# A change to a kernel

A Trainium2 kernel in raw Bass. Each change is traced through the code before it is run; then its result is given, and at the end why.

## The inputs

From the reference program:

~~~python
D_MODEL = 1024
BATCH = 1
SEQ = 512
DEPTH = 2
BLOCK_Q = 128
EPS = 1e-6
NEG_INF = -1e30
ROPE_THETA = 10000.0
MLA_HEADS = 8
MLA_Q_RANK = 256
MLA_KV_RANK = 128
MLA_NOPE = 64
MLA_ROPE = 32
MLA_QK = MLA_NOPE + MLA_ROPE
MLA_V = 64
SB_HEADS = 8
SB_DIM = 64
SB_WIDTH = SB_HEADS * SB_DIM
FOX_HEADS = 16
FOX_DIM = 64
FOX_WIDTH = FOX_HEADS * FOX_DIM
D_FF = ((8 * D_MODEL // 3 + 255) // 256) * 256
EVEN_IN = MLA_Q_RANK + MLA_KV_RANK + MLA_ROPE + 3 * SB_WIDTH
EVEN_OUT = MLA_HEADS * MLA_V + SB_WIDTH
ODD_IN = 3 * FOX_WIDTH + FOX_HEADS
ODD_OUT = FOX_WIDTH
DEPTH_2 = 1
N_MEM = 256
MLSTM_HEADS = 4
MLSTM_HEAD_DIM = D_MODEL // MLSTM_HEADS
MLSTM_DIM = MLSTM_HEADS * MLSTM_HEAD_DIM
MLSTM_CHUNK = 128
CONV_WIDTH = 4
SGU_GROUPS = 8
SGU_GROUP_DIM = D_MODEL // SGU_GROUPS
SGU_DIM = SGU_GROUPS * SGU_GROUP_DIM
SGU_CHUNK = 128
N_BRANCH = 2
IN_WIDTHS = (2 * MLSTM_DIM, MLSTM_DIM, MLSTM_DIM, MLSTM_HEADS, MLSTM_HEADS, SGU_DIM, SGU_DIM, N_BRANCH * D_MODEL)
def setup_inputs(seed=0):
    out = dict(first_inputs(seed))
    for name, value in second_inputs(seed + 1).items():
        if name != "x":
            out[name + "_2"] = value
    return out
def setup_inputs(seed=0):
    import zlib
    import numpy as np
    out = dict(_drawn_inputs(seed))
    spreads = {}
    factors = {'l0_mla_q_a_norm': 3.482,
     'l0_mla_q_norm': 2.677,
     'l0_mla_k_norm': 2.927,
     'norm_mix_g_2': 4.083,
     'b_gate_2': 8.0,
     'conv_b_2': 35.214,
     'mh_norm_g_2': 8.0,
     'sgu_norm_g_2': 5.923,
     'b_s_2': 5.2,
     'norm_x_g_2': 8.0,
     'norm_mem_g_2': 8.0,
     'norm_moe_g_2': 3.078,
     'b_rg_2': 29.988,
     'b_re_2': 19.912,
     'norm_f_g_2': 7.947}
    for name, (base, spread) in spreads.items():
        noise = np.random.default_rng([zlib.crc32(name.encode()), seed]).standard_normal(out[name].shape)
        drawn = base * np.exp(spread * noise) if base else spread * noise
        out[name] = __import__('jax').numpy.asarray(drawn.astype(out[name].dtype))
    for name, factor in factors.items():
        out[name] = (out[name] * factor).astype(out[name].dtype)
    return out
~~~

## The kernel

This version passes the check below. Parts that the changes do not touch are left out, as marked.

~~~python
from contextlib import ExitStack
import numpy as np
import concourse.bass as bass
from concourse import mybir
F32 = mybir.dt.float32
I32 = mybir.dt.int32
F32R = mybir.dt.float32r
U32 = mybir.dt.uint32
ALU = mybir.AluOpType
ACT = mybir.ActivationFunctionType
AX = mybir.AxisListType.X
P = 128
S = 512
NT = S // P
D = 1024
# ... lines 16 to 20 left out
SLOT = 4096
NS = 3
# ... lines 23 to 42 left out
NE = 32
NGR = 4
# ... lines 45 to 53 stand in the diff
        self.h, self.l, self.high_f = high, low, high.bitcast(F32)
    def __getitem__(self, at):
# ... lines 56 to 58 left out
        self.eng, self.sem, self.n = eng, sem, 0
    def mark(self, ins):
        self.n += 1
        ins.then_inc(self.sem, 1)
# ... lines 63 to 71 left out
def kernel_body(nc, I, out):
# ... lines 73 to 75 left out
    def sb(name, shape, dt=F32):
        return ctx.enter_context(nc.sbuf_tensor(name, shape, dt))
    def sem(name):
        return ctx.enter_context(nc.semaphore(name))
    with ctx:
# ... lines 81 to 86 left out
        ones = sb("ones", [P, P])
# ... lines 88 to 93 left out
        eidx = sb("eidx", [P, NE])
# ... lines 95 to 101 left out
        ffb = sb("ffb", [P, FH])
        bif = sb("bif", [P, 8])
        rbias = sb("rbias", [P, NGR + NE])
        ropec = sb("ropec", [P, NT, HALF])
        ropes = sb("ropes", [P, NT, HALF])
        posi = sb("posi", [P, NT], I32)
# ... lines 108 to 114 stand in the diff
                sb(f"pad{nc.sbuf_base}", [P, words])
        align(2048)
        xT = sb("xT", [P, KD, S])
# ... lines 118 to 144 left out
        ps = ctx.enter_context(nc.psum_tensor("ps", [P, NBANK, BANK], F32))
# ... lines 146 to 186 left out
        m_gxh, m_gxl, m_gt = sem("m_gxh"), sem("m_gxl"), sem("m_gt")
        m_si, m_hb, m_tr, m_hh = sem("m_si"), sem("m_hb"), sem("m_tr"), sem("m_hh")
        m_o, m_st = sem("m_o"), sem("m_st")
# ... lines 190 to 192 left out
        if on(7):
            obuf = nc.dram_tensor("expert_rows", [NROWS, D], F32, kind="Internal").ap()
            xs = nc.dram_tensor("expert_inputs", [NROWS, D], F32, kind="Internal").ap()
# ... lines 196 to 246 left out
        def high(eng, p):
# ... lines 248 to 253 left out
            else:
                eng.activation(w.h, raw, ACT.Copy).then_inc(w_hi, 1)
        def low(dve, p):
            raw, _, w, _ = pieces[p]
            dve.wait_ge(w_hi, p + 1)
            dve.tensor_tensor(w.l, raw, w.high_f, ALU.subtract).then_inc(w_lo, 1)
        class Quarters:
# ... lines 261 to 270 left out
            def low(self, dve, p, q):
                raw, _, w, _ = pieces[p]
                dve.wait_ge(w_hi, p + 1)
                dve.tensor_tensor(w.l[:, q, :], raw[:, q, :], w.high_f[:, q, :],
                                  ALU.subtract).then_inc(*((w_lq, 1) if q < 3 else (w_lo, 1)))
# ... lines 276 to 308 left out
        class Groups:
            def __init__(self, n, who):
# ... lines 311 to 315 left out
                for g, k in enumerate(self.who):
                    base[k] += 1
                    self.freed.append((sems[k], base[k]))
# ... lines 319 to 333 left out
        class Norm:
# ... lines 335 to 342 left out
            def chunk_act(self, act, k):
# ... lines 344 to 347 left out
                act.activation(self.turned.h[:, k, :], xT[:, k, :], ACT.Copy, scale=self.g(k)).then_inc(n_hi, 1)
# ... lines 349 to 475 left out
        def out_stage(src, wts, gain, row=True, before=None, ready=None, low_at=A0 + 4096, low_rows=False):
# ... lines 477 to 486 left out
            def place(g):
# ... lines 488 to 572 left out
        def ffn(norm, before, wg, wu, wd, gain, row=True):
# ... lines 574 to 1024 left out
        def angles_dve(dve, ch):
# ... lines 1026 to 1030 left out
            magic = 1.5 * 2.0 ** 23
# ... lines 1032 to 1071 left out
        if on(1):
# ... lines 1073 to 1215 left out
            def l0_dve(dve, ch):
# ... lines 1217 to 1261 left out
                for j in range(3):
                    dve.wait_ge(h_hi, j + 1)
                    d = cqT[:, j, :]
                    dve.scalar_tensor_tensor(out=d.l, in0=ps[:, gr0.bank(RT + j), :],
                                             scalar=cols2[:, QA + j:QA + j + 1], in1=d.high_f, op0=ALU.mult,
                                             op1=ALU.subtract).then_inc(ev, 1)
# ... lines 1268 to 1289 left out
                for n in range(2 * NT):
                    width = QK if n < NT else NOPE
                    dve.wait_ge(h_sq, n + 1)
                    dve.tensor_reduce(st[:, MH * n:MH * n + MH],
                                      head_sq[:, n % 2, 0:MH * width].rearrange("p (h c) -> p h c", c=width),
                                      AX, ALU.add).then_inc(h_rd, 1)
# ... lines 1296 to 1322 left out
            def l0_po(po, ch):
                norm0.root_po(po)
                po.wait_ge(ssd, ss0 + 1)
                po.tensor_tensor(ss[:, :], ss[:, :], nhalf[:, :].to_broadcast([P, 8]), ALU.pow).then_inc(rsd, 1)
                po.wait_ge(h_sum, 1)
                po.tensor_tensor(st[:, 0:64], st[:, 0:64], nhalf[:, :].to_broadcast([P, 64]), ALU.pow).then_inc(h_inv, 1)
# ... lines 1329 to 1348 left out
            Pb2, PT2, T1 = work(3072, 4, 512), work(5120, 2, 512), work(6144, 4, 512)
# ... lines 1350 to 1385 left out
            def sb_copy(act, u):
                if 0 <= u < U0:
# ... lines 1388 to 1391 left out
                    act.activation(PT2[:, u % 2, 0:L], ps[:, 5, 0:L], ACT.Copy).then_inc(b_pe, 1)
# ... lines 1393 to 1400 left out
            def sb_less(dve, ch, u, scanned):
                if 0 <= u < U0:
                    p = Pb2[:, u % 4, 0:causal(u)]
                    ch.wait(scanned)
                    dve.tensor_tensor(p, sb_bank(u), p, ALU.subtract).then_inc(b_w, 1)
# ... lines 1406 to 1477 left out
        def load_now(name, dst, src):
            s = sem(name)
            late.append((len(stages), dst, src, s))
            return s, 16
        zeroed = sem("zeroed")
        nothing = maskz[:, 0:256].rearrange("p (o c) -> p o c", o=1).to_broadcast([P, 4, 256])
# ... lines 1484 to 1490 stand in the diff
            FW = 65
            PAIR = 4 * NT * FW
# ... lines 1493 to 1514 left out
            rows_in, norm_in = gr, norm
# ... lines 1516 to 1530 left out
            def fp_act(act, ch):
                n = 0
                fsp.start(act)
                for job, R, j in qk_jobs:
# ... lines 1535 to 1537 left out
                    for t in range(NT):
# ... lines 1539 to 1542 left out
                        act.activation(head_rows(R, t, j), job.src(t).rearrange("p (a b c) -> p a b c", b=2, c=64),
                                       ACT.Copy, scale=rx[:, t:t + 1]).then_inc(ea, 1)
# ... lines 1545 to 1558 left out
            def fp_norm(eng, ch, which, R):
                eng.wait_ge(rsd, rs2 + which + 1)
                rows_in.wait_taken(eng, (9, 21)[which])
# ... lines 1562 to 1567 left out
            def fp_dve(dve, ch):
                fsp.start(dve)
                norm_in.sums_dve(dve, rows_in, NG)
                for n in range(16):
# ... lines 1572 to 1579 left out
                    if n == 7:
# ... lines 1581 to 1587 left out
                        rows_in.wait_taken(dve, 13)
# ... lines 1589 to 1591 left out
                for job, c in v_jobs:
# ... lines 1593 to 1595 left out
                    else:
                        rows_in.wait_taken(dve, 22)
                        rows_in.wait_taken(dve, 21)
# ... lines 1599 to 1606 left out
            def fp_po(po, ch):
                norm_in.root_po(po)
                rows_in.wait_taken(po, 3)
                ch.mark(po.memset(FQr[:, :, :, :, 64], 1.0))
                for which, R in enumerate((FQr, FKr)):
# ... lines 1612 to 1614 left out
                    po.tensor_tensor(s_, s_, nhalf[:, :].to_broadcast([P, nn]), ALU.pow).then_inc(rsd, 1)
# ... lines 1616 to 1637 left out
        if on(5):
# ... lines 1639 to 1677 left out
            def mp_act(act, ch):
# ... lines 1679 to 1698 left out
                for c, job in enumerate(vj):
                    msp.before(act, 5 + c)
                    if c:
                        act.wait_ge(i_ct, 1)
                        act.activation(CTm[0:LH, :], ps[0:LH, rows_mix.bank(23), :], ACT.Copy).then_inc(i_ct, 1)
# ... lines 1704 to 1868 left out
            def mg_act(act, ch):
# ... lines 1870 to 1873 left out
                for j, (job, (_, kind, half, _)) in enumerate(zip(gj, spec)):
# ... lines 1875 to 1892 left out
                    if j == GB + 1:
                        for k in range(KD):
                            act.wait_ge(q_mt, k // 2 + 1)
                            act.activation(memT.h[:, k, :], bank2(MEM + k // 2)[:, NM * (k % 2):NM * (k % 2) + NM],
                                           ACT.Copy, scale=gains[:, 8 * G_MEM + k:8 * G_MEM + k + 1]).then_inc(q_mh, 1)
                    for t in range(NT):
# ... lines 1899 to 1907 left out
                        else:
# ... lines 1909 to 1911 left out
                            act.activation(b, job.src(t), kind, scale=rx[:, t:t + 1]).then_inc(mida, 1)
# ... lines 1913 to 1929 left out
            def mg_dve(dve, ch):
# ... lines 1931 to 1933 left out
                dve.tensor_reduce(st[:, 0:16], sqm.rearrange("p t (h c) -> p (t h) c", c=DH), AX, ALU.add).then_inc(q_rd, 1)
                todo = []
                def finish(n, j, t):
                    kind, half, bcol = spec[j][1:]
# ... lines 1938 to 2007 left out
            def mg_po(po, ch):
                po.wait_ge(q_rd, 1)
                ch(po.tensor_scalar(st[:, 0:16], st[:, 0:16], 1.0 / DH, EPS, ALU.mult, ALU.add))
                po.tensor_tensor(st[:, 0:16], st[:, 0:16], nhalf[:, :].to_broadcast([P, 16]), ALU.pow).then_inc(q_rt, 1)
# ... lines 2012 to 2015 left out
                po.tensor_tensor(ss[:, 0:4], ss[:, 0:4], nhalf[:, :].to_broadcast([P, 4]), ALU.pow).then_inc(q_vr, 1)
# ... lines 2017 to 2021 left out
                po.tensor_tensor(ss[:, 4:6], ss[:, 4:6], nhalf[:, :].to_broadcast([P, 2]), ALU.pow).then_inc(q_mr, 1)
# ... lines 2023 to 2060 left out
        if on(7):
            NR, NPB = 5, 4
# ... lines 2063 to 2066 left out
            def early_work(off, *shape):
                return area(PB + 3 * 2 * PIECE, off, *shape)
            raws = ring + [area(0, i * SLOT, SLOT) for i in range(NS, NR)]
            XR = [moe(0, D), moe(3584, D)]
            HS = moe(1024, 512)
            HB = moe(2048, 512)
            HT = moe(2560, 4, P)
            US = moe(3072, 512)
            OB = moe(4608, D)
# ... lines 2076 to 2082 left out
            XT = [pair_of_blocks(actR, i) for i in range(2)]
# ... lines 2084 to 2090 left out
            GO = early_work(2720, NT, NGR)
            rowi, in_last, t8 = st[:, 0:8], st[:, 8:16], st[:, 16:24]
            row_last, gate_last, slot_at = st[:, 24:28], st[:, 28:32], st[:, 32:33]
            KEPT = [maskz[:, :], moe(1536, 512)]
            pick = [moe(5632 + t * P, P) for t in range(3)] + [rank1[:, :]]
            extra = early_work(2752, NE)
# ... lines 2097 to 2104 stand in the diff
            first_rank = early_work(3904, NT, 2)
            rowu = sb("rowu", [P, 2 * NT], U32)
            rowg = sb("rowg", [P, 2 * NT], U32)
            rw = Weights([(kpc(I["w_rg_2"][0]), 0), (kpc(I["w_re_2"][0]), NGR)], KD, P, 1)
            split.w.append(rw)
# ... lines 2110 to 2118 left out
            m_gl, m_gs, m_ul, m_us, m_dn, m_hz = (sem(n) for n in ("m_gl", "m_gs", "m_ul", "m_us", "m_dn", "m_hz"))
# ... lines 2120 to 2122 left out
            def first_of(dve, ch, oh, vals, m, n, tmpv):
                ch(dve.tensor_reduce(m, vals, AX, ALU.max))
                ch(dve.tensor_tensor(oh, vals, b3(m, n), ALU.is_equal))
                ch(dve.tensor_tensor(oh, oh, desc[:, NE - n:NE].rearrange("p (o c) -> p o c", o=1
                                                                          ).to_broadcast([P, NT, n]), ALU.mult))
                ch(dve.tensor_reduce(tmpv, oh, AX, ALU.max))
                ch(dve.tensor_tensor(oh, oh, b3(tmpv, n), ALU.is_equal))
# ... lines 2130 to 2144 stand in the diff
                w = raw_matrix(place_of[p // 4, p % 4 // 2])
                at = 2 * PIECE * (p % NPB)
                h = p % 2
                return w[:, 4 * h:4 * h + 4, :], Pair(*(area(PB, at + o, 4, EF, dt=F32R) for o in (0, PIECE)))
# ... lines 2149 to 2192 left out
            def first_rows_act(act):
                for c in range(2):
                    act.wait_ge(m_fr, c + 1)
                    act.activation(XR[0][:, c * 512:c * 512 + 512], ps[:, 2 + c, :], ACT.Copy).then_inc(m_fe, 1)
            def router_act(act, ch):
                act.activation(identR[:, :], ident[:, :], ACT.Copy).then_inc(m_id, 1)
# ... lines 2199 to 2211 left out
            def router_dve(dve, ch):
                norm.sums_dve(dve, gt, 1)
# ... lines 2214 to 2220 stand in the diff
                    ch.mark(dve.scalar_tensor_tensor(out=LG[:, t, :],
                                                     in0=ps[:, 1, t * (NGR + NE):(t + 1) * (NGR + NE)],
# ... lines 2223 to 2227 left out
                T1 = T32[:, 0:NT, :]
# ... lines 2229 to 2241 left out
                dve.tensor_tensor(s1[:, 5, :], m2, m1, ALU.subtract).then_inc(m_e1, 1)
                split_low(dve, 0)
                dve.wait_ge(m_rk, 1)
                RK = ps[:, 0, 0:P].rearrange("p (t e) -> p t e", t=NT)
                ch(dve.tensor_tensor(first_rank, RK[:, :, 0:2], As[:, 0:NT, 0:2], ALU.mult))
                wide = [P, 2 * NT, BL]
                dve.tensor_tensor(chosen_by_block,
                                  rank1[:, 0:BL].rearrange("p (o s) -> p o s", o=1).to_broadcast(wide),
                                  first_rank.rearrange("p t b -> p (t b)").rearrange("p (a o) -> p a o", o=1
                                                                                    ).to_broadcast(wide),
                                  ALU.is_equal).then_inc(m_sel, 1)
                cnt = ps[:, 0, P:P + NE]
# ... lines 2254 to 2269 stand in the diff
                                              ALU.mult))
                ch.wait()
                ch(dve.tensor_reduce(rowi, T32, AX, ALU.add))
                dve.tensor_copy(rowu[:, :], rowi).then_inc(m_row, 1)
                split_low(dve, 1)
                dve.wait_ge(m_e2, 1)
                ch(dve.tensor_reduce(s1[:, 6, :], T4, AX, ALU.add))
                ch(dve.tensor_scalar(s1[:, 7, :], s1[:, 5, :], 1.0, None, ALU.add))
                ch(dve.tensor_tensor(s1[:, 6, :], s1[:, 6, :], s1[:, 7, :], ALU.mult))
                ch(dve.reciprocal(gate[:, 0, :], s1[:, 6, :]))
# ... lines 2280 to 2286 stand in the diff
                ch(dve.tensor_reduce(val[0:1, 1:1 + NOVER], h1, AX, ALU.add))
                ch(dve.tensor_scalar(val[0:1, 1:1 + NOVER], val[0:1, 1:1 + NOVER], NE - 1.0, None, ALU.min))
                dve.tensor_copy(ft[0:1, :], val[0:1, :]).then_inc(m_done, 1)
            def ex_po(po, ch):
# ... lines 2291 to 2294 left out
                po.wait_ge(zeroed, 16 * len(blocks_to_zero))
# ... lines 2296 to 2301 left out
            def split_high(act, p):
# ... lines 2303 to 2308 left out
                act.activation(w.h, raw, ACT.Copy).then_inc(x_hi, 1)
            def split_low(dve, p):
                raw, w = split_of(p)
# ... lines 2312 to 2317 stand in the diff
                    pe.wait_ge(m_fe, 2)
                for half in range(2):
                    if m:
                        pe.wait_ge(m_gxl, 2 * (m - 1) + half + 1)
                    for j in range(4):
                        t = pe.transpose(ps[:, 2 + half, j * P:j * P + P],
                                         XR[m % 2].rearrange("p (s k) -> p k s", k=KD)[:, 4 * half + j, :], ident[:, :])
                    t.then_inc(m_gt, 1)
            def turned_rows(half, sides):
                return ps[:, 2 + half, :].rearrange("p (k b s) -> p b k s", k=4, b=2)[:, 0:sides]
            def cols_high(act, m, sides=2):
                for half in range(2):
                    act.wait_ge(m_gt, 2 * m + half + 1)
                    act.activation(XT[m % 2][:, 0:sides, 4 * half:4 * half + 4, 0:BL], turned_rows(half, sides),
                                   ACT.Copy).then_inc(m_gxh, 1)
            def cols_low(dve, m, sides=2):
                for half in range(2):
                    dve.wait_ge(m_gxh, 2 * m + half + 1)
                    k = slice(4 * half, 4 * half + 4)
                    dve.tensor_tensor(XT[m % 2][:, 0:sides, k, BL:P], turned_rows(half, sides),
                                      XT[m % 2][:, 0:sides, k, 0:BL].bitcast(F32), ALU.subtract).then_inc(m_gxl, 1)
            def up(pe, n, j, half):
                if half == 0 and n:
                    pe.wait_ge(*((m_gs, n) if j == 0 else (m_us, n)))
                if j == 0:
# ... lines 2343 to 2379 stand in the diff
                    pe.wait_ge(m_hh, n)
                else:
                    pe.wait_ge(m_hz, 1)
                for j in range(4):
                    m = pe.transpose(ps[:, 1, j * P:j * P + P], HB.rearrange("p (s k) -> p k s", k=4)[:, j, :],
                                     ident[:, :])
                m.then_inc(m_tr, 1)
            def turned_copy(act, n):
# ... lines 2388 to 2390 left out
                act.activation(HT, ps[:, 1, :].rearrange("p (k s) -> p k s", k=4), ACT.Copy).then_inc(m_hh, 1)
            def down(pe, n):
                pe.wait_ge(m_hh, n + 1)
                if n:
                    pe.wait_ge(m_o, 2 * n)
# ... lines 2396 to 2401 left out
                                      start=(k == 0), stop=(k == 3))
                m.then_inc(m_dn, 1)
# ... lines 2404 to 2418 stand in the diff
                for j in range(4):
                    m = pe.transpose(ps[:, 0, j * P:j * P + P], xT[:, 4 * c + j, t * P:t * P + P], ident[:, :])
                m.then_inc(y_tr, 1)
            def turned_back(act, i):
                t, c = divmod(i, 2)
                act.wait_ge(y_tr, i + 1)
                act.activation(xT[:, 4 * c:4 * c + 4, t * P:t * P + P],
                               ps[:, 0, :].rearrange("p (k s) -> p k s", k=4), ACT.Copy).then_inc(y_ev, 1)
            def last_rows(dve, ch):
# ... lines 2428 to 2437 stand in the diff
                ch(halves(gate_last))
                ch(dve.tensor_scalar(t8, rowi, -1.0, NROWS - 1.0, ALU.mult, ALU.add))
                ch(dve.tensor_tensor(t8, t8, in_last, ALU.mult))
                ch(dve.tensor_tensor(t8, t8, rowi, ALU.add))
                ch(dve.tensor_copy(rowg[:, :], t8))
# ... lines 2443 to 2445 left out
            def rows_to_all(pe):
                pe.wait_ge(m_lr, 1)
                pe.wait_ge(y_ev, 2 * NT)
                for t in range(NT):
                    m = pe.matmul(ps[:, 0, t * P:t * P + P], ones[:, :], pick[t], start=True, stop=True)
                m.then_inc(m_bc, 1)
            def picks(dve):
                dve.wait_ge(m_bc, 1)
                for t in range(NT):
# ... lines 2455 to 2465 stand in the diff
            def ex_pe(pe, ch):
                router_pe(pe)
# ... lines 2468 to 2478 left out
                for n in range(1, NB):
# ... lines 2480 to 2487 left out
                        turn_back(pe, n - BACK)
                    if n == BACK + 2 * NT:
# ... lines 2490 to 2495 stand in the diff
                def body(q, n):
                    turn_rows(pe, rows_of(n))
                    for j in range(2):
                        for half in range(2):
                            up(pe, n, j, half)
                    turn(pe, n)
                    down(pe, n)
                    pe.wait_ge(m_o, 2 * n + 2)
                over(pe, body)
            def ex_act(act, ch):
# ... lines 2506 to 2526 left out
                for n in range(1, NB):
# ... lines 2528 to 2537 left out
                        split_high(act, p + 2)
                    if more:
# ... lines 2540 to 2550 stand in the diff
                    for i in range(4):
                        split_high(act, 4 * n + i)
                    gate_low(act, n)
                    silu(act, n)
                    up_low(act, n)
                    turned_copy(act, n)
                    store(act, n)
                over(act, body)
            def ex_dve(dve, ch):
# ... lines 2560 to 2568 left out
                dve.memset(HB[BL:P, :], 0.0).then_inc(m_hz, 1)
# ... lines 2570 to 2576 left out
                for n in range(1, NB):
# ... lines 2578 to 2582 left out
                    if n + 1 < NB:
                        gate_sum(dve, n + 1)
                    if p + 2 < main:
# ... lines 2586 to 2591 stand in the diff
                        last_rows(dve, ch)
                    if n == BACK + 2 * NT + 1:
                        picks(dve)
                dve.wait_ge(m_done, 1)
                def body(q, n):
                    cols_low(dve, rows_of(n), 1)
                    for i in range(4):
                        split_low(dve, 4 * n + i)
                    gate_sum(dve, n)
# ... lines 2601 to 2608 stand in the diff
            def tile_of(t):
                return xT[:, :, t * P:t * P + P]
# ... lines 2611 to 2613 left out
            def root_of(po, ch, t):
                po.wait_ge(ssd, ss5 + t + 1)
                v = ss[:, t:t + 1]
                ch(po.tensor_scalar(v, v, 1.0 / D, EPS, ALU.mult, ALU.add))
                po.tensor_tensor(v, v, nhalf[:, :], ALU.pow).then_inc(rsd, 1)
            def fin_po(po, ch):
                po.wait_ge(m_done, 1)
# ... lines 2621 to 2627 stand in the diff
                        po.indirect_dma_start(
# ... lines 2629 to 2634 stand in the diff
            def fin_dve(dve, ch):
                def scaled_out(t):
# ... lines 2637 to 2660 left out
            def fin_act(act, ch):
                for t in range(NT):
# ... lines 2663 to 2665 left out
                    act.activation(in_turn(fsq), tile_of(t), ACT.Square, accum_out=ss[:, t:t + 1]).then_inc(ssd, 1)
            last_x = (xsd, u5)
            last_stage = len(stages)
            def fin_pe(pe, ch):
                pe.wait_ge(m_o, 2 * NB)
# ... lines 2671 to 2677 stand in the diff
        def run(eng, which, chain):
            ch = Chain(eng, chain)
# ... lines 2680 to 2704 left out
        def _(sp):
            def small_rows():
                for dst, src in crows[NROW:]:
                    sp.dma_start(dst, src).then_inc(c_row, 16)
# ... lines 2709 to 2711 left out
            for c, (loads, kt, n, _) in enumerate(chunks):
                if c >= NS:
                    sp.wait_ge(w_lo, chunks[c - NS][3])
                v = ring[c % NS][:, :kt * n].rearrange("p (k c) -> p k c", c=n)
                for src, c0 in loads:
                    with nc.allow_non_contiguous_dma(reason="narrow weights: gates and router"):
                        sp.dma_start(v[:, :, c0:c0 + src.shape[2]], src).then_inc(w_full[c % NS], 16)
# ... lines 2719 to 2724 left out
                if FIRST_ZERO <= c < FIRST_ZERO + len(blocks_to_zero):
                    if c == FIRST_ZERO:
                        sp.wait_ge(c_id, 1)
# ... lines 2728 to 2731 left out
            if on(7):
                def load(i, e):
                    j = order[i][1]
                    src = I[("w1_2", "w3_2", "w2_2")[j]][0, bass.ds(e, 1)].rearrange("o (p k) c -> p (o k) c", p=P)
                    if i >= NR:
                        n, kind = order[i - NR]
                        sp.wait_ge(*((m_dn, n + 1) if kind == 2 else (x_lo, piece(n, kind, 1) + 1)))
                    sp.dma_start(raw_matrix(i), src).then_inc(w_raw[i % NR], 16)
                def load_rows(m, first_row, rows):
                    if m >= 2:
                        sp.wait_ge(m_gt, 2 * (m - 1))
                    sp.dma_start(XR[m % 2][0:rows, :], xs[first_row:first_row + rows, :]).then_inc(m_xr[m % 2], 16)
                sp.wait_ge(w_lo, chunks[-1][3])
                for i in range(NS):
                    load(i, order[i][0])
                sp.wait_ge(mm, rw.m0 + 1)
                for i in range(NS, NR):
                    load(i, order[i][0])
                sp.wait_ge(m_sc, 16 * 2 * NT)
                sp.wait_ge(m_gt, 2)
                load_rows(1, P, P)
                for i in range(NR, 7):
# ... lines 2754 to 2774 stand in the diff
            sp.wait_ge(out_s, 16 * NT)
_INS = [
# ... lines 2777 to 2799 left out
~~~

## The check

Each version is built for the chip and then run in the instruction-level simulator with its race detector on. The run must end, and the outputs must be finite and agree with the reference within bounds. A version can fail by a data race, a semaphore race, a deadlock, NaN or inf, wrong values, a read of memory that it has not written, or a refusal by the build. The simulator fills memory that was never written with NaN and refuses most reads of bytes that still belong to an earlier tile.

## Change 1, to the kernel above

~~~diff
--- before.py
+++ after.py
@@ -45,9 +45,11 @@
 EPG = NE // NGR
 EF = 512
 BL = 64
-NB = NE + 1
+NB = NE
+LAST = NE - 1
+FIXED = 3
 NOVER = 15
-NROWS = 3072
+NROWS = 3200
 START, END = 1, 7
 class Pair:
     def __init__(self, high, low):
@@ -108,7 +110,7 @@
         CS = sb("CS", [P, NT, FH])
         FG = sb("FG", [P, 2, NT, FH])
         st = sb("st", [P, 128])
-        ft = sb("ft", [1, 16], I32)
+        ft = sb("ft", [1, 1 + NOVER + NE], I32)
         def align(to):
             words = -nc.sbuf_base % to // 4
             if words:
@@ -1484,7 +1486,7 @@
         FIRST_ZERO = 10
         blocks_to_zero = []
         if on(7):
-            blocks_to_zero = [(xs, n) for n in range(NROWS // P)] + [(obuf, n) for n in range(NE * BL // P, NROWS // P)]
+            blocks_to_zero = [(xs, n) for n in range(NROWS // P)] + [(obuf, NROWS // P - 1)]
         if on(2):
             norm, split = ffn(norm, split, I["l0_w_gate"], I["l0_w_up"], I["l0_w_down"], G_A1, False)
         if on(3):
@@ -2097,8 +2099,11 @@
             before_e = early_work(2784, NE)
             shift = early_work(2816, NE)
             row0 = early_work(2848, NE)
-            val = early_work(2880, 16)
+            val = early_work(512, 1 + NOVER + NE)
             hits = early_work(2912, NOVER, NE)
+            limit, place, key, swap, moved, rank_of, tie, to_last, is_last = (
+                early_work(576 + NE * i, NE) for i in range(9))
+            top, far = early_work(864, 1), early_work(865, 1)
             xn = moe(1920, NT, D)
             chosen = early_work(3392, NT, P)
             chosen_by_block = early_work(3392, 2 * NT, BL)
@@ -2130,15 +2135,18 @@
             order = [(0, 0), (0, 1)]
             for n in range(NB):
                 order += [(n + 1, 0), (n + 1, 1), (n, 2)] if n + 1 < NB else [(n, 2)]
-            for n in range(NB, NE + NOVER):
+            for n in range(NB, NB + NOVER):
                 order += [(n, j) for j in range(3)]
             place_of = {m: i for i, m in enumerate(order)}
             def piece(n, j, half):
                 return 4 * n + 2 * j + half
+            def block_of(n):
+                return n if n < NB else n + 1
             def rows_of(n):
-                return n // 2 if n < NE else NE // 2 + n - NE
+                return n // 2 if n < NB else NE // 2 + 1 + n - NB
             def side_of(n):
-                return n % 2 if n < NE else 0
+                return n % 2 if n < NB else 0
+            SECOND = NE // 2
             def raw_matrix(i):
                 return raws[i % NR].rearrange("p (k c) -> p k c", c=(EF, EF, D)[order[i][1]])
             def split_of(p):
@@ -2214,7 +2222,12 @@
                 dve.wait_ge(mm, rw.m0 + 1)
                 dve.tensor_copy(LT[0:NGR + NE, :], ps[0:NGR + NE, 0, :]).then_inc(m_lt, 1)
                 ch.mark(dve.memset(As[:, NT, :], 0.0))
-                ch.mark(dve.tensor_scalar(row0, eidx[:, :], float(BL), -1.0, ALU.mult, ALU.add))
+                ch.mark(dve.tensor_scalar(tie, eidx[:, :], float(LAST), 1.0 / BL, ALU.is_equal, ALU.mult))
+                ch.mark(dve.tensor_scalar(is_last, eidx[:, :], float(LAST), -1.0, ALU.is_equal, ALU.mult))
+                ch.mark(dve.tensor_scalar(to_last, eidx[:, :], -1.0, float(LAST), ALU.mult, ALU.add))
+                ch(dve.tensor_scalar(rank_of, eidx[:, :], 1.0, None, ALU.add))
+                ch.mark(dve.scalar_tensor_tensor(out=rank_of, in0=eidx[:, :], scalar=FIXED - 0.5, in1=rank_of,
+                                                 op0=ALU.is_gt, op1=ALU.mult))
                 dve.wait_ge(m_lg, 1)
                 norm.wait_col(dve)
                 for t in range(NT):
@@ -2254,16 +2267,30 @@
                 magic = 1.5 * 2.0 ** 23
                 ch(dve.tensor_scalar(extra, cnt, 1.0 / BL, -1.0 / BL - 0.5 + 0.5 / BL, ALU.mult, ALU.add))
                 ch(dve.tensor_scalar(extra, extra, magic, magic, ALU.add, ALU.max))
+                ch.mark(dve.scalar_tensor_tensor(out=key, in0=extra, scalar=magic, in1=tie,
+                                                 op0=ALU.subtract, op1=ALU.add))
                 ch(dve.tensor_scalar(extra, extra, magic, None, ALU.subtract))
-                ch(dve.tensor_tensor_scan(before_e, ones[:, 0:NE], extra, 0.0, ALU.mult, ALU.add))
+                ch(dve.scalar_tensor_tensor(out=key, in0=key, scalar=1.0, in1=rank_of, op0=ALU.min, op1=ALU.mult))
+                ch(dve.tensor_reduce(top, key, AX, ALU.max))
+                ch(dve.tensor_scalar(swap, key, top, None, ALU.is_equal))
+                ch.mark(dve.tensor_tensor_reduce(moved, swap, to_last, 1.0, 0.0, ALU.mult, ALU.add, far))
+                ch(dve.scalar_tensor_tensor(out=key, in0=extra, scalar=1.0, in1=swap, op0=ALU.min, op1=ALU.mult))
+                ch.mark(dve.tensor_tensor(place, eidx[:, :], moved, ALU.add))
+                ch(dve.tensor_tensor(extra, extra, key, ALU.subtract))
+                ch.mark(dve.tensor_tensor_scan(before_e, ones[:, 0:NE], extra, 0.0, ALU.mult, ALU.add))
+                ch(dve.scalar_tensor_tensor(out=place, in0=is_last, scalar=far, in1=place, op0=ALU.mult, op1=ALU.add))
+                ch.mark(dve.tensor_scalar(limit, swap, float(BL), BL + 0.5, ALU.mult, ALU.add))
+                ch.mark(dve.tensor_scalar(row0, place, float(BL), -1.0, ALU.mult, ALU.add))
+                ch(dve.tensor_tensor(shift, before_e, extra, ALU.subtract))
                 ch.mark(dve.tensor_tensor(ROW, RK, row0.rearrange("p (o e) -> p o e", o=1).to_broadcast([P, NT, NE]),
                                           ALU.add))
-                ch(dve.tensor_tensor(shift, before_e, extra, ALU.subtract))
-                ch(dve.tensor_tensor(shift, shift, eidx[:, :], ALU.subtract))
-                ch(dve.tensor_scalar(shift, shift, float(BL), float((NE - 1) * BL), ALU.mult, ALU.add))
-                ch(dve.scalar_tensor_tensor(out=T1, in0=RK, scalar=BL + 0.5,
-                                            in1=shift.rearrange("p (o e) -> p o e", o=1).to_broadcast([P, NT, NE]),
-                                            op0=ALU.is_gt, op1=ALU.mult))
+                ch(dve.tensor_tensor(shift, shift, place, ALU.subtract))
+                ch.mark(dve.tensor_tensor(T1, RK, limit.rearrange("p (o e) -> p o e", o=1).to_broadcast([P, NT, NE]),
+                                          ALU.is_gt))
+                ch(dve.tensor_tensor(shift, shift, swap, ALU.subtract))
+                ch(dve.tensor_scalar(shift, shift, float(BL), float(NE * BL), ALU.mult, ALU.add))
+                ch(dve.tensor_tensor(T1, T1, shift.rearrange("p (o e) -> p o e", o=1).to_broadcast([P, NT, NE]),
+                                     ALU.mult))
                 ch(dve.tensor_tensor(ROW, ROW, T1, ALU.add))
                 for k in range(2):
                     ch.mark(dve.tensor_tensor(T32[:, NT * k:NT * k + NT, :], A2[:, NT * k:NT * k + NT, :], ROW,
@@ -2280,7 +2307,8 @@
                 ch.mark(dve.tensor_tensor(gate[:, 1, :], gate[:, 0, :], s1[:, 5, :], ALU.mult))
                 h1 = hits[0:1, :, :]
                 wide = [1, NOVER, NE]
-                ch.mark(dve.tensor_copy(val[:, 0:1], before_e[:, NE - 1:NE]))
+                ch.mark(dve.tensor_scalar(val[0:1, 0:1], before_e[0:1, NE - 1:NE], 1.0, None, ALU.add))
+                ch.mark(dve.tensor_copy(val[0:1, 1 + NOVER:1 + NOVER + NE], place[0:1, :]))
                 ch(dve.tensor_tensor(h1, before_e[0:1, :].rearrange("p (o c) -> p o c", o=1).to_broadcast(wide),
                                      rank1[0:1, 0:NOVER].rearrange("p (q o) -> p q o", o=1).to_broadcast(wide),
                                      ALU.is_lt))
@@ -2312,6 +2340,8 @@
                 dve.wait_ge(x_hi, p + 1)
                 dve.tensor_tensor(w.l, raw, w.high_f, ALU.subtract).then_inc(x_lo, 1)
             def turn_rows(pe, m):
+                if m > SECOND:
+                    pe.wait_ge(m_us, NB)
                 if m:
                     pe.wait_ge(m_xr[m % 2], 16 * (m // 2 + m % 2))
                 else:
@@ -2343,37 +2373,58 @@
                     pe.wait_ge(m_gxl, 2 * rows_of(n) + half + 1)
                 p = piece(n, j, half)
                 pe.wait_ge(x_lo, p + 1)
-                x, w = XT[rows_of(n) % 2], split_of(p)[1]
-                for k in range(4):
-                    pe.matmul(ps[:, 4 + j, :], x[:, side_of(n), 4 * half + k, :], w.h[:, k, :],
-                              start=(half == 0 and k == 0), stop=False)
-                    m = pe.matmul(ps[:, 4 + j, :], x[:, side_of(n), 4 * half + k, :], w.l[:, k, :],
-                                  start=False, stop=(half == 1 and k == 3))
+                w = split_of(p)[1]
+                rows = [(XT[rows_of(n) % 2][:, side_of(n)], 4 + j)]
+                if n == LAST:
+                    pe.wait_ge(m_gxl, 2 * SECOND + 2)
+                    rows.append((XT[SECOND % 2][:, 0], 2 + j))
+                for x, b in rows:
+                    for k in range(4):
+                        pe.matmul(ps[:, b, :], x[:, 4 * half + k, :], w.h[:, k, :],
+                                  start=(half == 0 and k == 0), stop=False)
+                        m = pe.matmul(ps[:, b, :], x[:, 4 * half + k, :], w.l[:, k, :],
+                                      start=False, stop=(half == 1 and k == 3))
                 m.then_inc(x_use, 1)
             def gate_low(act, n):
                 act.wait_ge(x_use, piece(n, 0, 1) + 1)
                 if n:
                     act.wait_ge(m_hb, n)
-                act.activation(HS[0:BL, :], ps[BL:P, 4, :], ACT.Copy).then_inc(m_gl, 1)
+                m = act.activation(HS[0:BL, :], ps[BL:P, 4, :], ACT.Copy)
+                if n == LAST:
+                    m = act.activation(HS[BL:P, :], ps[0:BL, 2, :], ACT.Copy)
+                m.then_inc(m_gl, 1)
             def gate_sum(dve, n):
                 dve.wait_ge(m_gl, n + 1)
-                dve.tensor_tensor(HS[0:BL, :], ps[0:BL, 4, :], HS[0:BL, :], ALU.add).then_inc(m_gs, 1)
+                m = dve.tensor_tensor(HS[0:BL, :], ps[0:BL, 4, :], HS[0:BL, :], ALU.add)
+                if n == LAST:
+                    m = dve.tensor_tensor(HS[BL:P, :], ps[BL:P, 2, :], HS[BL:P, :], ALU.add)
+                m.then_inc(m_gs, 1)
+            def rows_in(n):
+                return P if n == LAST else BL
             def silu(act, n):
                 act.wait_ge(m_gs, n + 1)
-                act.activation(HS[0:BL, :], HS[0:BL, :], ACT.Silu).then_inc(m_si, 1)
+                h = HS[0:rows_in(n), :]
+                act.activation(h, h, ACT.Silu).then_inc(m_si, 1)
             def up_low(act, n):
                 act.wait_ge(x_use, piece(n, 1, 1) + 1)
                 if n:
                     act.wait_ge(m_hb, n)
-                act.activation(US[0:BL, :], ps[BL:P, 5, :], ACT.Copy).then_inc(m_ul, 1)
+                m = act.activation(US[0:BL, :], ps[BL:P, 5, :], ACT.Copy)
+                if n == LAST:
+                    m = act.activation(US[BL:P, :], ps[0:BL, 3, :], ACT.Copy)
+                m.then_inc(m_ul, 1)
             def gated(dve, n):
                 dve.wait_ge(m_ul, n + 1)
-                dve.tensor_tensor(US[0:BL, :], ps[0:BL, 5, :], US[0:BL, :], ALU.add).then_inc(m_us, 1)
+                m = dve.tensor_tensor(US[0:BL, :], ps[0:BL, 5, :], US[0:BL, :], ALU.add)
+                if n == LAST:
+                    m = dve.tensor_tensor(US[BL:P, :], ps[BL:P, 3, :], US[BL:P, :], ALU.add)
+                m.then_inc(m_us, 1)
                 dve.wait_ge(m_us, n + 1)
                 dve.wait_ge(m_si, n + 1)
                 if n:
                     dve.wait_ge(m_tr, n)
-                dve.tensor_tensor(HB[0:BL, :], HS[0:BL, :], US[0:BL, :], ALU.mult).then_inc(m_hb, 1)
+                r = slice(0, rows_in(n))
+                dve.tensor_tensor(HB[r, :], HS[r, :], US[r, :], ALU.mult).then_inc(m_hb, 1)
             def turn(pe, n):
                 pe.wait_ge(m_hb, n + 1)
                 if n:
@@ -2404,15 +2455,15 @@
             def store(act, n):
                 act.wait_ge(m_dn, n + 1)
                 if n:
-                    act.wait_ge(m_st, 16 * (n if n < NE else n - 1))
+                    act.wait_ge(m_st, 16 * (n if n < NB else n - 1))
                 for h in range(2):
                     act.activation(OB[0:BL, h * 512:h * 512 + 512], ps[0:BL, 6 + h, :], ACT.Copy).then_inc(m_o, 1)
                 act.wait_ge(m_o, n * 2 + 2)
-                act.dma_start(obuf[n * BL:n * BL + BL, :], OB[0:BL, :]).then_inc(m_st, 16)
+                act.dma_start(obuf[block_of(n) * BL:block_of(n) * BL + BL, :], OB[0:BL, :]).then_inc(m_st, 16)
             def keep(act, n):
                 act.wait_ge(m_dn, n + 1)
                 for h in range(2):
-                    act.activation(KEPT[h][0:BL, :], ps[0:BL, 6 + h, :], ACT.Copy).then_inc(m_o, 1)
+                    act.activation(KEPT[h], ps[:, 6 + h, :], ACT.Copy).then_inc(m_o, 1)
             def turn_back(pe, i):
                 t, c = divmod(i, 2)
                 pe.wait_ge(*((y_ev, i) if i else (m_done, 1)))
@@ -2428,10 +2479,10 @@
                 def halves(out):
                     return dve.tensor_tensor(out, t8[:, 0:NT], t8[:, NT:2 * NT], ALU.add)
                 ch.mark(dve.tensor_reduce(slot_at, tri[:, :], AX, ALU.add))
-                ch(dve.tensor_scalar(t8, rowi, NE * BL - 0.5, None, ALU.is_gt))
-                ch(dve.scalar_tensor_tensor(out=in_last, in0=rowi, scalar=NE * BL + BL - 0.5, in1=t8,
+                ch(dve.tensor_scalar(t8, rowi, LAST * BL - 0.5, None, ALU.is_gt))
+                ch(dve.scalar_tensor_tensor(out=in_last, in0=rowi, scalar=LAST * BL + P - 0.5, in1=t8,
                                             op0=ALU.is_lt, op1=ALU.mult))
-                ch(dve.tensor_scalar(t8, rowi, -1.0, float(NE * BL + P), ALU.mult, ALU.add))
+                ch(dve.tensor_scalar(t8, rowi, -1.0, float(LAST * BL + P), ALU.mult, ALU.add))
                 ch(dve.tensor_tensor(t8, t8, in_last, ALU.mult))
                 ch(halves(row_last))
                 ch(dve.tensor_tensor(t8, rinv[:, 0:2 * NT], in_last, ALU.mult))
@@ -2455,11 +2506,11 @@
                     m = dve.tensor_scalar(pick[t], ps[:, 0, t * P:t * P + P], slot_at, None, ALU.is_equal)
                 m.then_inc(m_sl, 1)
             def over(eng, body):
-                n_over = eng.value_load(ft[0:1, 0:1], min_val=0, max_val=NOVER)
+                n_over = eng.value_load(ft[0:1, 0:1], min_val=0, max_val=NOVER + 1)
                 with ExitStack() as nest:
-                    for q in range(NB - NE, NOVER):
-                        nest.enter_context(eng.If(n_over > q))
-                        body(q, NE + q)
+                    for q in range(NOVER):
+                        nest.enter_context(eng.If(n_over > q + 1))
+                        body(q, NB + q)
             def expert_of(eng, q):
                 return eng.value_load(ft[0:1, 1 + q:2 + q], min_val=0, max_val=NE - 1)
             main, BACK = 4 * NB, 6
@@ -2490,6 +2541,8 @@
                         rows_to_all(pe)
                     if n % 2 == 0 and n + 2 < NB:
                         turn_rows(pe, n // 2 + 1)
+                    if n == LAST - 2:
+                        turn_rows(pe, SECOND)
                     if n + 1 < NB:
                         up(pe, n + 1, 1, 1)
                 pe.wait_ge(m_done, 1)
@@ -2540,11 +2593,13 @@
                         silu(act, n + 1)
                     if p + 3 < main:
                         split_high(act, p + 3)
-                    (store if n < NE else keep)(act, n)
+                    (store if n < LAST else keep)(act, n)
                     if 0 <= n - BACK < 2 * NT:
                         turned_back(act, n - BACK)
                     if n % 2 == 0 and n + 2 < NB:
                         cols_high(act, n // 2 + 1)
+                    if n == LAST - 2:
+                        cols_high(act, SECOND, 1)
                 act.wait_ge(m_done, 1)
                 def body(q, n):
                     cols_high(act, rows_of(n), 1)
@@ -2586,6 +2641,8 @@
                         split_low(dve, p + 2)
                     if n % 2 == 0 and n + 2 < NB:
                         cols_low(dve, n // 2 + 1)
+                    if n == LAST - 2:
+                        cols_low(dve, SECOND, 1)
                     if p + 3 < main:
                         split_low(dve, p + 3)
                     if n == BACK + 2 * NT - 1:
@@ -2601,8 +2658,8 @@
                     gated(dve, n)
                 over(dve, body)
             stage(ex_pe, ex_act, ex_dve, ex_po, False)
-            gbuf = [raws[4 if i < 4 else 2][:, (i % 4) * D:(i % 4) * D + D] for i in range(2 * NT)]
-            fsq = raws[1][:, 0:D]
+            gbuf = [raws[4 if i < 4 else 1][:, (i % 4) * D:(i % 4) * D + D] for i in range(2 * NT)]
+            fsq = raws[3][:, 0:D]
             y = raws[0].rearrange("p (t c) -> p t c", t=NT)
             def in_turn(v):
                 return v.rearrange("p (k c) -> p k c", c=P)
@@ -2621,7 +2678,7 @@
                 def body(q, n):
                     po.wait_ge(m_st, 16 * n)
                 over(po, body)
-                po.wait_ge(m_st, 16 * NE)
+                po.wait_ge(m_st, 16 * LAST)
                 po.wait_ge(m_lr, 1)
                 for t in range(NT):
                     for k in range(2):
@@ -2629,6 +2686,7 @@
                             out=gbuf[2 * t + k], out_offset=None, in_=obuf,
                             in_offset=bass.IndirectOffsetOnAxis(ap=rowg[:, k * NT + t:k * NT + t + 1], axis=0),
                         ).then_inc(g_in[2 * t + k], 16)
+                po.wait_ge(m_gt, 2 * SECOND + 2)
                 po.dma_start(gfin, every(I["norm_f_g_2"])).then_inc(gfin_in[0], 16)
                 for t in range(NT):
                     root_of(po, ch, t)
@@ -2671,7 +2729,7 @@
                 pe.wait_ge(m_sl, 1)
                 for t in range(NT):
                     for c in range(2):
-                        m = pe.matmul(ps[:, 2 * t + c, :], pick[t][0:BL, :], KEPT[c][0:BL, :], start=True, stop=True)
+                        m = pe.matmul(ps[:, 2 * t + c, :], pick[t], KEPT[c], start=True, stop=True)
                     m.then_inc(tr, 1)
             stage(fin_pe, fin_act, fin_dve, fin_po)
         block = ctx.enter_context(nc.Block())
@@ -2754,21 +2812,25 @@
                     load(i, order[i][0])
                 load_rows(2, 2 * P, P)
                 sp.wait_ge(m_done, 1)
-                n_over = sp.value_load(ft[0:1, 0:1], min_val=0, max_val=NOVER)
-                spare = expert_of(sp, 0)
+                n_over = sp.value_load(ft[0:1, 0:1], min_val=0, max_val=NOVER + 1)
+                at_turn = {n: n for n in range(FIXED)}
                 for i in range(7, 3 * NB):
                     n, kind = order[i]
                     m = n // 2 + 1
-                    if kind == 0 and n % 2 == 0 and m <= NE // 2:
-                        load_rows(m, m * P, P if m < NE // 2 else BL)
-                    load(i, n if n < NE else spare)
+                    if n not in at_turn:
+                        at_turn[n] = expert_of(sp, NOVER + n)
+                    if kind == 0 and n % 2 == 0 and m < SECOND:
+                        load_rows(m, m * P, P)
+                    if kind == 0 and n == LAST - 2:
+                        load_rows(SECOND, SECOND * P, BL)
+                    load(i, at_turn[n])
                 with ExitStack() as nest:
-                    for q in range(NB - NE, NOVER):
-                        nest.enter_context(sp.If(n_over > q))
-                        load_rows(NE // 2 + q, (NE + q) * BL, BL)
+                    for q in range(NOVER):
+                        nest.enter_context(sp.If(n_over > q + 1))
+                        load_rows(rows_of(NB + q), block_of(NB + q) * BL, BL)
                         e = expert_of(sp, q)
                         for j in range(3):
-                            load(3 * (NE + q) + j, e)
+                            load(3 * (NB + q) + j, e)
                 for t in range(NT):
                     sp.wait_ge(xsd, last_x[1] + t + 1)
                     sp.dma_start(out[0, t * P:(t + 1) * P, :], y[:, t, :]).then_inc(out_s, 16)
~~~

### Trace

**Step 1. The diff, in order.**
- Constants: `NB` 33→32, `LAST`=31, `FIXED`=3, `NROWS` 3072→3200.
- `ft` grows to [1,48].
- Zeroing: 25 blocks of `xs`, and only the last block of `obuf`.
- `val` moves to early_work 512; nine 32-wide vectors at 576..863; `top`, `far` at 864 and 865.
- `order`, `block_of`, `rows_of`, `side_of`, `SECOND`=16.
- Router: `tie`, `is_last`, `to_last`, `rank_of`; then key/top/swap/place/limit/shift arithmetic; `val` and `ft` contents.
- `turn_rows` gains a wait on `m_us`. `up`, `gate_low`, `gate_sum`, `silu`, `up_low`, `gated` use banks 2 and 3 and partitions 64..127 for block 31.
- `store`, `keep`, `last_rows`, `over`; an extra turn of rows 16 at n=29 on PE, ACT and DVE.
- `gbuf`, `fsq`, waits in `fin_po`, full-height `pick`/`KEPT` matmuls; SP loads by `at_turn`.

**Step 2. Is the swapped expert unique?** `rank_of` is e+1 for e≥3, else 0. `key` = min(extra+tie,1)·rank_of. An expert with an extra block gets e+1; expert 31 without one gets 32/64=0.5. So `top`≥0.5 and exactly one entry equals it. `moved` = swap·(31−e), `far` the same number. `place[e]`=31, and `place[31]` = 31−far = e. The swap is its own inverse, so `place` also answers "which expert has turn n".

**Step 3. Row numbers.** Ordinary overflow, rank 65, exclusive sum x: 64·place−1+65+64(x−place)+2048 = 64(33+x). `block_of(32+q)`=33+q agrees. Swapped expert, rank 129, `limit` 128.5: 64·31+128+64(x−31−1)+2048 = 64(33+x). Ranks 1..128 land at 1984..2111, blocks 31 and 32. With q at most 14 the highest block is 47, ending at row 3072; the zeroed block is 3072..3199, and `rowg` sends `in_last` rows to 3199. Every other gathered row belongs to a stored block, so dropping the old zeroing leaves no unwritten read.

**Step 4. Chain ordering in the router.** `ch.mark(key...)` reads `extra`, and the following `ch(...)` rewrites it in place. This is a read followed by a write on VectorE, whose queue the Trainium skill calls strict FIFO. Its warning concerns a read after a write, and each such pair needs checking: `top` after `ch(key)`; `swap` after `ch(top)`; `place` reads `moved` after a later `ch`; the place update reads `far` after waits; `limit` and `row0` are marked before `ch(shift)`, and their readers follow it. `ch.mark(T1)` is followed by `ch(shift-swap)` before T1 is used. `Chain.mark` counts every marked instruction; the call's body is left out, but its use agrees with a wait on the count.

**Step 5. `val` and `ft`.** Column 0 is total+1, columns 1..15 come from the hits reduction, and 16..47 from `place`. All 48 are written before `tensor_copy(ft...)`. SP reads 1+15+31=47 at most, after `m_done`. `n_over > q+1` means total > q, and the load maximum is 16. `hits` uses the reduced `before_e`, giving the right expert.

**Step 6. Early space.** Is 512..865 free? `hits` (2912..3391) and `chosen` (3392..3903) do not touch it. Some other early definitions are left out. These offsets are also in the high half of piece slot 3 (0..2047), which ACT's `split_high(3)` writes. The ACT prelude and the waits in `split_high` are left out. The question stays open as a risk; no visible line shows a clash.

**Step 7. Row buffers.** `load_rows(16)` comes at order (29,0) and waits `m_gt`≥30, which means turns 0..14 are done. Turn 14 stands in PE's n=26, whose weights are all loaded before (29,0), so there is no cycle. XR[0] receives m=2,4,...,16: eight loads, 128, equal to 16·(8+0). For m=17, XR[1] has nine loads, 144, equal to 16·(8+1). Rows 64..127 of XR[0] keep finite old data; only side 0 is copied.

**Step 8. XT[0] reuse.** It held blocks 28 and 29. `up(29,1,1)` ends PE's n=28 body, and `turn_rows(16)` follows in n=29. ACT's `cols_high(16,1)` waits for `m_gt` 33 and 34, and matmuls complete in program order. `up(31)` waits for `m_gxl`≥34, counting 17 turns of two.

**Step 9. Banks 2 and 3.** For n=31, bank 2+j takes high rows at 0..63 and low rows at 64..127. ACT copies 0..63 to `HS[64:128]` and DVE adds 64..127: the correct sum. The `m_gxl` wait clears former readers. ACT reads banks 4 and 2 while PE fills 5 and 3, so there is no bank collision. The next writer is turn 17, held by `m_us`≥32; `fin_pe` waits for `m_o`≥64. Single increments sit on the later instruction of each FIFO pair, as in `picks`. Both SBUF/PSUM inputs start at 64, and PSUM supplies only one.

**Step 10. `m_st` and `m_o`.** Stores 0..30 give 496, which `fin_po` awaits as 16·31. Overflow n=32 waits 16·31 before reusing `OB`, and gives 512; `po` waits 16·32. Every n adds two to `m_o`, so `down(32)` waits 64 and body 32 waits 66. Counts agree.

**Step 11. The wide last block.** `HB` gets 128 rows, and the transposes and `HT` are 128 wide. `keep` reads `ps[:, 6+h, :]`; the left operand of `down` is in left-out lines, so its width cannot be confirmed. The old memset of `HB[BL:P]` and the full `turned_copy` are compatible with a full-width product. In overflow the upper HB rows are finite and their outputs are not read. `row_last` = 2112−row, 128 down to 1, which keeps the old form against `slot_at`; `pick` is written on all partitions.

**Step 12. Final buffers.** The last main loads are 91..95, in slots 1,2,3,4,0. `gbuf` uses slots 4 and 1, loads (30,2) and (29,2); `m_st`≥496 implies down(30) is complete. `fsq` on slot 3 follows the splits of (31,1), which precede down(31). `y` stays in slot 0 and is produced after `KEPT` has been used. Under overflow `po` waits for each block's store. `m_gt`≥34 is reachable.

**Step 13. Build matters.** `ft` adds 128 bytes before an `align(2048)`. SP makes up to 45 `value_load`s, 29 of them new; the Trainium skill does not say how many registers are available. No printed line shows a refusal.

**Step 14. Weighing.** The printed counts, rows and bank hand-overs close. The riskiest new access is `up(31)` writing banks 2 and 3 while reading XT[0], closed by `pe.wait_ge(m_gxl, 2 * SECOND + 2)`. The remaining risks are the unseen early space, the width of `down`, and SP registers. The forecast is a pass.

Verdict before the run: it passes the check (chance of passing: 73 in 100).

### Result

The version was refused by the build.

~~~text
AssertionError: SBUF tensor area125_175 offset=191876 not aligned to 32
  line 2859, in kernel: kernel_body(nc, aps, out)
  line 2106, in kernel_body: top, far = early_work(864, 1), early_work(865, 1)
  line 2070, in early_work: return area(PB + 3 * 2 * PIECE, off, *shape)
  line 131, in area: placed[at] = nc.alloc_sbuf_tensor_at(f"area{len(placed)}", [P, n], dt, offset=arena + 4 * (base + off))
~~~

## Trying a fix

The message names byte offset 191876, which is 5996 * 32 + 4. `area` places `early_work(865, 1)` at `arena + 4 * (base + off)`, one 4-byte word after the aligned 864. The change's `top, far` line set this off. One two-word area, sliced twice, needs no area at 865 and claims no further word. The build stops there, before a second fault of the change: `def rows_in(n)` rebinds, in the same function `kernel_body`, the name set by `rows_in, norm_in = gr, norm`. `fp_dve`, `fp_po` and `fp_norm` look that name up only when they are called, after all definitions, so they would find a function without `wait_taken`. The helper therefore needs a name of its own; renaming it touches three lines, fewer than renaming the group object.

~~~diff
--- before.py
+++ after.py
@@ -2104,5 +2104,6 @@
             limit, place, key, swap, moved, rank_of, tie, to_last, is_last = (
                 early_work(576 + NE * i, NE) for i in range(9))
-            top, far = early_work(864, 1), early_work(865, 1)
+            top_far = early_work(864, 2)
+            top, far = top_far[:, 0:1], top_far[:, 1:2]
             xn = moe(1920, NT, D)
             chosen = early_work(3392, NT, P)
@@ -2400,9 +2401,9 @@
                     m = dve.tensor_tensor(HS[BL:P, :], ps[BL:P, 2, :], HS[BL:P, :], ALU.add)
                 m.then_inc(m_gs, 1)
-            def rows_in(n):
+            def block_height(n):
                 return P if n == LAST else BL
             def silu(act, n):
                 act.wait_ge(m_gs, n + 1)
-                h = HS[0:rows_in(n), :]
+                h = HS[0:block_height(n), :]
                 act.activation(h, h, ACT.Silu).then_inc(m_si, 1)
             def up_low(act, n):
@@ -2424,5 +2425,5 @@
                 if n:
                     dve.wait_ge(m_tr, n)
-                r = slice(0, rows_in(n))
+                r = slice(0, block_height(n))
                 dve.tensor_tensor(HB[r, :], HS[r, :], US[r, :], ALU.mult).then_inc(m_hb, 1)
             def turn(pe, n):
~~~

The one area starts at 191872, a multiple of 32, and `far` becomes a `[P, 1]` slice of it. `rows_in` again names the group object in the `fp_` functions, and block 31 still gets its 128 rows through `block_height`. Still unproved are the form of `tensor_tensor_reduce`, SP's registers, and when `split_high(3)` writes over the high half that holds the new vectors. The traced counts close, so a pass is more likely than not. Chance of passing: 62 in 100.

The patched version passed the check.

The run confirms that the patched build is accepted and passes; the patched version was not run on a chip. The patch cures the placement fault for the check and gives up no part of the change. No run tested the renaming alone. That the `fp_` functions are called only after all definitions is likely but not shown, because the staging code is in left-out lines. The second fault is therefore inferred from the code, and no message reports it. Starting `far` at word 872 would also meet the rule.

## Why change 1 failed

The rule that decides is the builder's: each placed SBUF tensor must start at a multiple of 32 bytes. The Trainium skill's SBUF page asks only that an operand start at a multiple of its element size. A slice inside a placed tensor needs only that, so `far` may sit one word into `top_far`. Before the change, the printed `early_work` offsets were all multiples of 8 words.

The second fault is one of Python scope: a closure takes the value that a name has at the call, so a later `def` in `kernel_body` replaces the earlier binding for it.

On a chip. The build refuses this version, so no program exists and nothing reaches a chip.

The trace in hindsight. Step 6 asked only whether 512..865 was free, not where a tensor may start. Step 13 then closed with "No printed line shows a refusal", looking only at the growth of `ft` and at registers. The printed offsets gave the hint: 2720, 2752, 3392 and 3904 are all multiples of 8 words, and 865 is not.

No step visited the new name `rows_in`, although `fp_dve` and `fp_po` already called `rows_in.wait_taken(...)`. Step 14's list of the remaining risks was therefore incomplete, since it held neither fault, and its forecast of a pass was wrong.

Step 3's claim that less zeroing of `obuf` suffices agrees with the passing run: the patched version still zeroes only its last block. The same run met no clash in the early space that step 6 left open, and no refusal over the width of `down` or SP's registers.

To carry over. When a change places new small tensors at hand-picked offsets, work out each start in bytes against the builder's 32-byte placement rule, as well as checking overlap. When it adds a helper inside one large function, search that function for earlier uses of the name in closures that are called later.
